# A change to a kernel

A Trainium2 kernel in Tile. Each change is traced through the code before it is run; then its result is given, and at the end why.

## The inputs

From the reference program:

~~~python
D_MODEL = 1024
BATCH = 1
SEQ = 1024
DEPTH = 1
GRID_W = 64
CTX_LEN = 256
HEAD_DIM = 64
N_Q_HEADS = 8
N_KV_HEADS = 2
GROUP = N_Q_HEADS // N_KV_HEADS
WINDOW = 128
BLOCK = 128
ROPE_THETA = 10000.0
N_FOURIER_GROUPS = 4
FOURIER_GROUP_CH = 128
FOURIER_W = N_FOURIER_GROUPS * FOURIER_GROUP_CH
Q_W = N_Q_HEADS * HEAD_DIM
KV_W = N_KV_HEADS * HEAD_DIM
IN_W = Q_W + 2 * KV_W + FOURIER_W + 2 * D_MODEL
D_FF = 2816
CONV_WIDTH = 3
EPS = 1e-6
NEG = -1e30
kernel_name = "hybrid_swa_fnet_convffn_dit_block"
_drawn_inputs = setup_inputs
def setup_inputs(seed: int = 0) -> dict:
    key = jax.random.key(seed)
    ks = jax.random.split(key, 19)
    f32 = jnp.float32
    D = D_MODEL
    def nrm(k, shape, s):
        return jax.random.normal(k, shape, f32) * s
    return {
        'x': nrm(ks[0], (BATCH, SEQ, D), 1.0),
        'c': nrm(ks[1], (BATCH, D), 1.0),
        'ctx': nrm(ks[2], (BATCH, CTX_LEN, D), 1.0),
        'c_ctx': nrm(ks[3], (D,), 1.0),
        'w_mod': nrm(ks[4], (DEPTH, D, 6 * D), 0.5 * D ** -0.5),
        'b_mod': nrm(ks[5], (DEPTH, 6 * D), 0.01),
        'g_pre1': 1.0 + nrm(ks[6], (DEPTH, D), 0.05),
        'g_post1': 1.0 + nrm(ks[7], (DEPTH, D), 0.05),
        'g_pre2': 1.0 + nrm(ks[8], (DEPTH, D), 0.05),
        'g_post2': 1.0 + nrm(ks[9], (DEPTH, D), 0.05),
        'w_in': nrm(ks[10], (DEPTH, D, IN_W), D ** -0.5),
        'sink': nrm(ks[11], (DEPTH, N_Q_HEADS), 0.5),
        'w_pa': nrm(ks[12], (DEPTH, Q_W, D), Q_W ** -0.5),
        'w_pf': nrm(ks[13], (DEPTH, FOURIER_W, D), FOURIER_W ** -0.5),
        'w_out': nrm(ks[14], (DEPTH, D, D), D ** -0.5),
        'w_up': nrm(ks[15], (DEPTH, D, 2 * D_FF), D ** -0.5),
        'conv_w': nrm(ks[16], (DEPTH, CONV_WIDTH, D_FF), CONV_WIDTH ** -0.5),
        'conv_b': nrm(ks[17], (DEPTH, D_FF), 0.01),
        'w_down': nrm(ks[18], (DEPTH, D_FF, D), D_FF ** -0.5),
    }
def setup_inputs(seed=0):
    import zlib
    import numpy as np
    out = dict(_drawn_inputs(seed))
    spreads = {}
    factors = {'b_mod': 3.678,
     'g_pre1': 3.364,
     'g_post1': 3.702,
     'g_pre2': 2.998,
     'g_post2': 3.798,
     'sink': 64.0,
     'conv_b': 28.297}
    for name, (base, spread) in spreads.items():
        noise = np.random.default_rng([zlib.crc32(name.encode()), seed]).standard_normal(out[name].shape)
        drawn = base * np.exp(spread * noise) if base else spread * noise
        out[name] = __import__('jax').numpy.asarray(drawn.astype(out[name].dtype))
    for name, factor in factors.items():
        out[name] = (out[name] * factor).astype(out[name].dtype)
    return out
~~~

## The kernel

This version passes the check below. Parts that the changes do not touch are left out, as marked.

~~~python
import math
from contextlib import ExitStack
import numpy as np
import concourse.bass as bass
import concourse.tile as tile
from concourse import mybir
from concourse._compat import with_exitstack
F = mybir.dt.float32
R = mybir.dt.float32r
AF = mybir.ActivationFunctionType
ALU = mybir.AluOpType
AX = mybir.AxisListType
P = 128
D = 1024
S = 1024
L = 256
NT = S // P
KT = D // P
# ... lines 19 to 30 left out
def block_kernel(ctx: ExitStack, tc: tile.TileContext, t: dict, out: bass.AP, dbg: dict):
    nc = tc.nc
    PSUM = bass.MemoryType.PSUM
    def pool(name, bufs=1, side=None, space=None):
# ... lines 35 to 39 left out
        return tc.alloc_tile_pool(name=name, bufs=bufs, reuse_waits="tile", **kw) if space != bass.MemoryType.DRAM else tc.alloc_tile_pool(name=name, bufs=bufs, space=space)
# ... lines 41 to 45 left out
    def s(name, dtype=F):
        return spool.tile([P, 512], dtype, tag="s", name=name, bufs=40)
# ... lines 48 to 50 left out
    def tt(out, a, b, op, eng=None):
        return (eng or nc.vector).tensor_tensor(out=out, in0=a, in1=b, op=op)
    def add(out, a, b, eng=None):
        return tt(out, a, b, ALU.add, eng)
    def sub(out, a, b, eng=None):
        return tt(out, a, b, ALU.subtract, eng)
    def mul(out, a, b, eng=None):
        return tt(out, a, b, ALU.mult, eng)
    def split(hi, lo, src, lo_eng=None):
        copy(hi, src)
        sub(lo, src, fbits(hi), lo_eng)
    def mm3(ps, a, b, start, stop):
        (ah, al), (bh, bl) = a, b
        nc.tensor.matmul(ps, ah, bh, start=start, stop=False, skip_group_check=True)
        nc.tensor.matmul(ps, ah, bl, start=False, stop=False, skip_group_check=True)
        nc.tensor.matmul(ps, al, bh, start=False, stop=stop, skip_group_check=True)
# ... lines 67 to 72 left out
    ax = const.tile([P, 2, KT], F, name="ax")
    sx = const.tile([P, 2, KT], F, name="sx")
    a2 = const.tile([P, KT], F, name="a2")
    s2 = const.tile([P, KT], F, name="s2")
# ... lines 77 to 85 left out
    def tiny(name, n, bufs=4, dtype=F):
        return small.tile([P, n], dtype, tag=f"ty{n}", name=name, bufs=bufs)
    def rstd_of(parts, name, fill=None):
        v = tiny(f"v{name}", 1, 16)
        add(v, parts[:, 0:1], parts[:, 1:2])
        nc.vector.tensor_scalar(out=v, in0=v, scalar1=1.0 / D, scalar2=EPS, op0=ALU.mult, op1=ALU.add)
# ... lines 92 to 98 left out
        nc.vector.scalar_tensor_tensor(out=n1, in0=r, scalar=v, in1=r, op0=ALU.mult, op1=ALU.mult)
        nc.vector.tensor_scalar(out=n1, in0=n1, scalar1=-0.5, scalar2=1.5, op0=ALU.mult, op1=ALU.add)
# ... lines 101 to 103 left out
    def rstd_steps(parts, name):
        v, sq, r, n1, r2 = (tiny(f"{n}{name}", 1, 16) for n in ("v", "sq", "r", "n1", "r2"))
        def one():
            add(v, parts[:, 0:1], parts[:, 1:2])
            nc.vector.tensor_scalar(out=v, in0=v, scalar1=1.0 / D, scalar2=EPS, op0=ALU.mult, op1=ALU.add)
            nc.scalar.activation(out=sq, in_=v, func=AF.Sqrt)
        def two():
            nc.vector.reciprocal(out=r, in_=sq)
            nc.vector.scalar_tensor_tensor(out=n1, in0=r, scalar=v, in1=r, op0=ALU.mult, op1=ALU.mult)
            nc.vector.tensor_scalar(out=n1, in0=n1, scalar1=-0.5, scalar2=1.5, op0=ALU.mult, op1=ALU.add)
# ... lines 114 to 123 left out
    MOV = {"P1": "B11", "P2": "B21", "P3": "B22", "P4": "T4n", "P5": "T1", "P6": "T2", "P7": "T3"}
    OPS = ("B11", "B21", "T2", "T1", "T3", "T4n", "B22")
    def hb_tiles(hp, ops, n, ta="ha", tb="hb"):
        res = {}
        for o in ops:
            a = [hp.tile([P, 3, 512], R, tag=ta, name=f"{o}a{i}", bufs=n) for i in range(2)]
            b = [hp.tile([P, 1, 512], R, tag=tb, name=f"{o}b{i}", bufs=n) for i in range(2)]
            res[o] = list(zip(a, b))
        return res
    def hb_puts(hb, o, srcs, eng=None):
        for i, ks in ((0, slice(0, 3)), (1, slice(3, 4))):
            for c, src in srcs.items():
                split(*(x[i][:, :, c * P:(c + 1) * P] for x in hb[o]), src.rearrange("p (k n) -> p k n", k=4)[:, ks, :], eng)
    def hb_part(hb, o, cs, k0, k1, eng=None):
        for c, src in cs.items():
            for i, (a, b) in enumerate(((0, 3), (3, 4))):
                a, b = max(a, k0), min(b, k1)
                if a < b:
                    split(*(x[i][:, a - 3 * i:b - 3 * i, c * P:(c + 1) * P] for x in hb[o]),
                          src[:, a * P:b * P].rearrange("p (k n) -> p k n", n=P), eng)
    def moving(hb):
        return {o: [[a[:, 0, :], a[:, 1, :], a[:, 2, :], b[:, 0, :]] for a, b in hb[o]] for o in hb}
    START = [(j, p) for p in ("P1", "P2", "P5", "P6", "P7") for j in range(3)] + [(0, "P4"), (0, "P3")]
    STA = {"P1": "A11", "P2": "A12", "P3": "S4", "P4": "A22", "P5": "S1", "P6": "S2", "P7": "S3"}
    BANK = {"P1": "X", "P6": "X", "P7": "X", "P4": "X", "P5": "Y", "P3": "Y", "P2": "Z"}
    FIRST = {"P1", "P5", "P2"}
    def wino_items(n, start=()):
        items = list(start)
        for i in range(n + 1):
            for p in ("P1", "P2", "P4", "P3", "P6", "P5", "P7"):
                j = i - 1 if p in ("P4", "P3") else i
                if 0 <= j < n and (j, p) not in items:
                    items.append((j, p))
# ... lines 157 to 163 stand in the diff
            ld, _, nm, _, nk = pairs[j]
            parts = ld[p]
            w = nk * P
            if len(parts) == 1:
                st[j][STA[p]] = s(f"r{p}_{nm}")[:, :w]
                load(out=st[j][STA[p]], in_=parts[0])
                return
            if 2 * w <= 512:
                both = s(f"b{p}_{nm}", R)
                st[j][p] = both[:, :w], both[:, w:2 * w]
            else:
                st[j][p] = s(f"h{p}_{nm}", R)[:, :w], s(f"l{p}_{nm}", R)[:, :w]
            for x, src in zip(st[j][p], parts):
                load(out=fbits(x), in_=src)
        def do_load(j, keys=("A11", "A21", "A12", "A22")):
            ld, _, nm, _, nk = pairs[j]
            for k in keys:
                if k not in st[j]:
                    st[j][k] = s(f"{k}_{nm}")[:, :nk * P]
                    ld(k, st[j][k])
        def do_add(j, o):
            d, nm, w = st[j], pairs[j][2], pairs[j][4] * P
            if o in d:
# ... lines 187 to 202 stand in the diff
            nm, w = pairs[j][2], pairs[j][4] * P
            st[j][p] = (s(f"h{p}_{nm}", R)[:, :w], s(f"l{p}_{nm}", R)[:, :w])
            split(*st[j][p], st[j][STA[p]], eng)
            if not ready(j):
                rest(j)
        def rest(j):
            if "P1" in st[j] and "S3" in st[j]:
                do_add(j, "S2")
                if "P2" in st[j]:
                    do_add(j, "S4")
        def do_mm(j, p, ks=None):
            d, (_, _, nm, hb, nk) = st[j], pairs[j]
            b = BANK[p]
# ... lines 216 to 218 left out
            bh, bl = hb[MOV[p]]
            for k in ks or range(nk):
                mm3(d[b], (hi[:, k * P:(k + 1) * P], lo[:, k * P:(k + 1) * P]), (bh[k], bl[k]),
                    p in FIRST and k == 0, k == nk - 1)
        def do_evac(j, p):
            d, ev, nm = st[j], pairs[j][1], pairs[j][2]
            if p in ("P1", "P6", "P7"):
                d["s" + p] = s(f"sn{p}_{nm}")
                copy(d["s" + p], d["X"])
            q = {"P2": (11, "Z", "sP1"), "P3": (12, "Y", "sP6"), "P4": (21, "X", None), "P7": (22, "Y", "sP7")}.get(p)
            return ev(q[0], d[q[1]], d.get(q[2])) if q else None
        def do_hi(j, p):
            if p in st[j] or ("half", p) in st[j]:
                return
            nm, w = pairs[j][2], pairs[j][4] * P
            st[j]["half", p] = (s(f"h{p}_{nm}", R)[:, :w], s(f"l{p}_{nm}", R)[:, :w])
            copy(st[j]["half", p][0], st[j][STA[p]])
        def do_lo(j, p):
            if p in st[j]:
                return
            st[j][p] = hi, lo = st[j].pop(("half", p))
            sub(lo, st[j][STA[p]], fbits(hi))
            if not ready(j):
                rest(j)
        due = {}
        def at_item(k, *fns):
            due.setdefault(k, []).extend(fns)
        def flush(k):
            fns = due.pop(k, [])
# ... lines 248 to 253 left out
        def ahead(k):
            for i in range(k + 1, min(k + 12, m)):
                j, p = items[i]
                if ready(j):
                    if i <= k + (9 if len(pairs[j][0][p]) == 1 else 6) and (j, p) not in seen["l"]:
# ... lines 259 to 263 left out
            for i in range(k + 1, min(k + 6, m)):
                j = items[i][0]
                if not ready(j) and j not in seen["a"]:
                    seen["a"].add(j)
                    do_add(j, "S1")
                    do_add(j, "S3")
                    rest(j)
            for n, fn in ((4, do_lo), (5, do_hi)):
                for i in range(k + 1, min(k + n, m)):
                    if fn is do_lo and ("half", items[i][1]) not in st[items[i][0]] and items[i][1] not in st[items[i][0]]:
                        do_hi(*items[i])
                    fn(*items[i])
        def run2(k0, k1):
            for k in range(k0, k1):
                for h in hooks.get(k, ()):
                    h()
                ahead(k)
                flush(k)
                j, p = items[k]
                do_mm(j, p)
                d, ev, nm = st[j], pairs[j][1], pairs[j][2]
                if p in ("P1", "P6", "P7"):
                    d["s" + p] = s(f"sn{p}_{nm}")
                    copy(d["s" + p], d["X"])
                    if ready(j):
                        at_item(k + 1, lambda ev=ev, q={"P1": 11, "P6": 12, "P7": 22}[p], x=d["s" + p]: ev(q, None, x))
                q = {"P2": (11, "Z", "sP1"), "P3": (12, "Y", "sP6"), "P4": (21, "X", None), "P7": (22, "Y", "sP7")}.get(p)
# ... lines 291 to 294 left out
        m = len(items)
        def lead(k):
            for ahead, what in ((11, "l"), (5, "a"), (3, "c")):
                if 0 <= k + ahead < m:
                    j, p = items[k + ahead]
# ... lines 300 to 304 left out
                    elif j not in seen[what]:
# ... lines 306 to 308 left out
                        else:
                            do_add(j, "S1")
                            do_add(j, "S3")
                            rest(j)
        def main(k):
            do_mm(*items[k])
            with tc.high_priority(offset=300):
                post[k + 1] = do_evac(*items[k])
            after(k)
        def after(k):
# ... lines 319 to 324 left out
        def run(k0, k1):
            for k in range(k0, k1):
                for h in hooks.get(k, ()):
                    h()
                lead(k)
                if k >= 0:
                    main(k)
            if k1 == m:
                after(m)
        def mm(k, ks=None):
            do_mm(*items[k], ks)
        def evac(k, late=False):
            post[k + 1] = do_evac(*items[k])
            if not late:
                after(k)
        def evac2(k):
            do_evac(*items[k])
        if slots:
            return run2, ahead, flush, due, do_load, do_conv, do_add, mm, evac2, st
        return run, lead, main, do_load, do_conv, do_add, mm, evac, after, st
    psA = pool("psA", 1, space=PSUM)
    def ps(name):
        return psA.tile([P, 512], F, tag="ps", name=name, bufs=8)
    for r0 in range(0, VROWS, P):
# ... lines 349 to 351 left out
        pv = ps(f"pv{r0}")
# ... lines 353 to 355 left out
    nc.scalar.activation(out=small.tile([P, 1], F, name="warm"), in_=sv[:, 0:1], func=AF.Sqrt, scale=0.0)
    mul(sv, sv, vec[:, VC:VC + 16])
    hbp = pool("hb1", 1, side="right")
    hb = hb_tiles(hbp, ("B11", "T1"), 4, "ga", "gb")
    misc = pool("miscW", 1, side="left")
    sv32 = misc.tile([P, KT, 32], F, name="sv32")
# ... lines 362 to 368 left out
    def wm_load(k, c0):
        wm = misc.tile([P, 512], F, tag="wm", name=f"wm{c0}_{k}", bufs=6)
# ... lines 371 to 381 left out
    def wm_stage(q):
        for k in range(KT):
            i = q % 2 * 8 + k
            if i == 15:
                a = misc.tile([P, 512], F, tag="wm", name=f"wm{q}", bufs=6)
            else:
                if i % 3 == 0:
                    st_.append(hbp.tile([P, 3, 512], F, tag="ha", name=f"ws{q}{i}", bufs=10))
# ... lines 390 to 400 left out
    def x_norm(tk, fill=()):
# ... lines 402 to 440 left out
    def x_first(tk, ks=range(4), kh=0, eng=None):
# ... lines 442 to 523 left out
    mov = moving(hb)
    def w_in_pair(c1, c2, post, nm):
        return (w_quads(w_in, c1, c2), raw_evac(post, nm), nm, mov, 4)
    def g_pair(j):
        return w_in_pair(GA0 + j * P, GF0 + j * P, post_g(j), f"g{j}")
    pairs = []
    for j in range(6):
        pairs.append(g_pair(j))
        if j == 2:
            pairs.append(w_in_pair(K0, V0, post_kv, "kv"))
        if j in (2, 4):
            pairs.append(w_in_pair(Q0 + (j - 2) * P, Q0 + (j - 1) * P, post_q(j - 2), f"q{j - 2}"))
    pairs += [w_in_pair(F0 + j * P, F0 + (j + 1) * P, post_f(j), f"f{j}") for j in (0, 2)]
    pairs += [g_pair(j) for j in (6, 7)]
    items = wino_items(len(pairs), START)
    hooks = {}
    def at(k, *fns):
        hooks.setdefault(k, []).extend(fns)
    def gate_rows(i, h):
# ... lines 543 to 547 left out
        def done(rows):
            bt, gp = gtr[i, h]
            pg = ps(f"pg{i}{h}")
# ... lines 551 to 557 left out
    def col_vec(w, h):
        def done(rows):
            pc = ps(f"pc{w}{h}")
# ... lines 561 to 565 left out
            else:
                add(a2[:, ks], pc[:, :4], vec[:, VSC2 + h * 4:VSC2 + h * 4 + 4])
                nc.vector.scalar_tensor_tensor(out=a2[:, ks], in0=a2[:, ks], scalar=1.0, in1=vec[:, VG2 + h * 4:VG2 + h * 4 + 4],
                                               op0=ALU.add, op1=ALU.mult)
# ... lines 570 to 574 left out
    def ada_load(g, ks, spare=True):
        for k in ks:
            if k < 6 and spare:
                if k % 3 == 0:
                    st_.append(hbp.tile([P, 3, 512], F, tag="ha", name=f"wa{g}{k}", bufs=10))
# ... lines 580 to 583 left out
    def ada_rows(g, half):
        if half == 0:
            rowp[g] = ps(f"ar{g}")
# ... lines 587 to 601 left out
    for g in (6, 7):
        k0 = 28 + (g - 6) * 10
        for k in range(KT):
# ... lines 605 to 613 left out
    def ctx_norm(i):
        xt = cxt[i]
        ss = tiny(f"css{i}", 2, 8)
        for h in range(2):
            junk = s(f"jc{i}{h}")
            nc.scalar.activation(out=junk, in_=xt[h], func=AF.Square, accum_out=ss[:, h:h + 1])
# ... lines 620 to 622 left out
    def ctx_turn(i):
        for kh, pt in enumerate(transpose8(cxt[i], ps, f"c{i}")):
            for k in range(4):
# ... lines 626 to 630 left out
                if kh == 0:
                    nc.scalar.activation(out=o, in_=pt[:, k * P:(k + 1) * P], func=AF.Identity, scale=a, bias=b)
                else:
                    nc.vector.tensor_scalar(out=o, in0=pt[:, k * P:(k + 1) * P], scalar1=a, scalar2=b, op0=ALU.mult, op1=ALU.add)
    def ctx_split():
        for j in range(4):
            hc[j] = (s(f"hch{j}", R), s(f"hcl{j}", R))
# ... lines 638 to 642 left out
    def fold_group(g):
# ... lines 644 to 649 left out
        sub(tu[:, g:g + 1], pt_[:, o:o + 1], pt_[:, o + 1:o + 2])
        sub(tu2[:, g:g + 1], pt_[:, o + 2:o + 3], pt_[:, o + 3:o + 4])
# ... lines 652 to 654 left out
        sub(fo[:, 1:], f0[:, 1:], f1[:, :0:-1])
# ... lines 656 to 658 left out
        for w, src in enumerate((fe, fo)):
            d = s(f"fd{g}{w}")
            for e, op in enumerate((add, sub) if w == 0 else (sub, add)):
# ... lines 662 to 667 left out
    NI = len(items)
    where = {it: k for k, it in enumerate(items)}
    NP = len(pairs)
# ... lines 671 to 673 left out
    def ctx_kv():
        pkv = [ps(f"pkv{m}") for m in range(2)]
        for j in range(4):
            wh, wl = wkv[j]
            for k in range(2):
                for m in range(2):
                    o = k * 256 + m * P
                    mm3(pkv[m][:, :L], (wh[:, o:o + P], wl[:, o:o + P]), tuple(x[:, k * L:(k + 1) * L] for x in hc[j]),
                        j == 0 and k == 0, j == 3 and k == 1)
        kcs.append(s("kcs", R))
# ... lines 684 to 686 left out
    kx = where[NP - 5, "P1"] - 14
# ... lines 688 to 692 left out
    def late_loads(i):
# ... lines 694 to 703 left out
        elif i == 2:
            for j in range(4):
                wr = wkv[j]
                wkv[j] = (s(f"wkvh{j}", R), s(f"wkvl{j}", R))
                split(*wkv[j], wr)
        elif i == 3:
            for h in range(2):
                vT.append(s(f"vT{h}"))
                load(out=vT[h], in_=v_d[:, h * 512:(h + 1) * 512])
        else:
            for j in range(2):
                dtr[0, j] = s(f"dt0{j}")
# ... lines 716 to 722 stand in the diff
        wm_stage(0)
        wm_stage(1)
        for j in range(3):
            pre(j, ("A11",))
        wm_stage(2)
        wm_stage(3)
        x_load(4)
        x_load(5)
        pre(0, ("A12",))
        x_load(6)
        x_load(7)
        pre(1, ("A12",))
        pre(2, ("A12",))
        for j in range(3):
            pre(j, ("A21", "A22"))
        rope_load()
        hb.update(hb_tiles(hbp, [o for o in OPS if o not in hb], 10))
        mov.update(moving(hb))
        for tk in range(2):
            x_square(tk)
        x_norm(0)
        for tk in range(2, 4):
            x_square(tk)
        for tk in range(2):
# ... lines 747 to 752 left out
        for tk in range(2, 4):
# ... lines 754 to 769 left out
        hb_part(hb, "B11", {c: hraw[c, 0] for c in (0, 2, 1, 3)}, 0, 2)
        mod_rows(1, range(8))
        ada_load(0, range(KT))
        conv(0, "P1")
        mm(0, range(2))
        mod_copy(1)
        conv(1, "P1")
        mod_turn(1)
        mod_vec(1)
        for tk in range(4):
            x_first(tk, (2, 3), 0, alt_(tk))
        mm(1, range(2))
        conv(2, "P1")
        hb_part(hb, "B11", {c: hraw[c, 0] for c in (0, 2, 1, 3)}, 2, 4)
        mm(2, range(2))
        mod_rows(2, range(8))
        ada_load(1, range(KT))
# ... lines 787 to 798 left out
        ada_load(2, range(KT))
        hb_part(hb, "B21", b21, 0, 2)
        conv(0, "P2")
# ... lines 802 to 806 left out
        def turn(tk, kh):
            p_ = ps(f"ptx{tk}{kh}")
# ... lines 809 to 811 left out
        def t1(c, eng=None):
            sub(hraw[c, 0], hraw[c + 4, 0], hraw[c, 0], eng)
        for c in range(4):
            x_second(c, (2, 3), engs[c])
        hb_part(hb, "B21", b21, 2, 4)
        mm(3)
        x_norm(4)
        for tk in (4, 5):
            x_scale(tk, 0, nc.vector)
        conv(1, "P2")
        x_square(6)
        x_square(7)
        for tk in (4, 5):
            turn(tk, 0)
        conv(2, "P2")
        mm(4)
        x_norm(6)
        for tk in (6, 7):
            x_scale(tk, 0, nc.vector)
        for tk in (4, 5):
            x_first(tk, range(4), 0, alt_(tk))
        ada_rows(0, 0)
        for tk in (6, 7):
            turn(tk, 0)
        for tk in (6, 7):
# ... lines 837 to 839 left out
        for c in range(4):
            t1(c)
        sums(0, "S1")
        hb_puts(hb, "T1", {c: hraw[c, 0] for c in range(4)})
        conv(0, "P5")
        ada_copy(0)
        ada_load(3, range(KT))
        for tk in range(4, 8):
# ... lines 848 to 851 left out
        ada_load(4, range(KT))
        for tk in (4, 5):
            turn(tk, 1)
        for j in range(3):
            evac(j)
        for j in range(3, 6):
            evac(j, True)
        sums(1, "S1")
        conv(1, "P5")
        for tk in (4, 5):
            x_first(tk, range(4), 1)
        mm(6)
        for tk in (6, 7):
            turn(tk, 1)
        sums(2, "S1")
        conv(2, "P5")
        for tk in (6, 7):
# ... lines 869 to 871 left out
        for j in range(3):
            sums(j, "S3")
            sums(j, "S2")
        conv(0, "P6")
        mm(8)
        ada_rows(2, 1)
        for c in range(4):
            sub(hraw[c, 0], hraw[c + 4, 1], hraw[c, 0])
        hb_puts(hb, "T2", {c: hraw[c, 0] for c in range(4)})
        ada_copy(2)
        ada_load(5, range(KT))
        ada_rows(3, 0)
        ada_rows(3, 1)
        conv(1, "P6")
        conv(2, "P6")
# ... lines 887 to 889 left out
        for j in range(4, 9):
            after(j)
        evac(9)
        for c in range(4):
            sub(hraw[c + 4, 0], hraw[c + 4, 1], hraw[c + 4, 0])
        mm(10)
        ada_rows(4, 1)
        hb_puts(hb, "T3", {c: hraw[c + 4, 0] for c in range(4)})
        mm(11)
        ada_rows(5, 0)
        for j in range(3):
            conv(j, "P7")
        ada_copy(4)
        evac(10)
        evac(11)
        for c in range(4):
            sub(hraw[c, 0], hraw[c, 1], hraw[c, 0])
        for k in range(-12, 12):
            lead(k)
        mm(12)
        ada_rows(5, 1)
        hb_puts(hb, "T4n", {c: hraw[c, 0] for c in range(4)})
# ... lines 912 to 1052 left out
    class Unit:
# ... lines 1054 to 1091 left out
        def turn(self, j):
# ... lines 1093 to 1095 left out
            self.parts[j] = (m2(f"ph{self.nm}{j}", R), m2(f"pl{self.nm}{j}", R))
# ... lines 1097 to 1118 left out
    def merge_w(w, j, nm, eng=nc.gpsimd, raw=None):
        if raw is None:
            raw = merge_raw(w, j, nm)
        hi, lo = s(f"wh{nm}{j}", R), s(f"wl{nm}{j}", R)
# ... lines 1123 to 1125 left out
    def pf_load(i):
        j, h = divmod(i, 2)
        if j < KT:
# ... lines 1129 to 1132 left out
    def pf_weights(j):
        if j < KT:
            pfw[j] = merge_w(t["w_pf"], j, "pf", raw=pfw[j])
    pfp = {}
    def pf_tile(i, ks):
# ... lines 1138 to 1141 left out
        for k in ks:
            mm3(pfp[i], (hi[:, k * P:(k + 1) * P], lo[:, k * P:(k + 1) * P]), four[k, h], k == 0, k == 3)
# ... lines 1144 to 1147 left out
    def att_split(h, js=range(4)):
        for j in js:
            kv, k = divmod(j, 2)
            ah[j, h] = (s(f"ah{j}{h}", R), s(f"al{j}{h}", R))
# ... lines 1152 to 1178 left out
    PA = ((0, 0), (1, 0), (0, 1), (1, 1)) + tuple((j, h) for j in range(2, KT) for h in range(2))
    pal, msp = {}, {}
# ... lines 1181 to 1184 left out
    def pa_tile(j, h, pp):
        hi, lo = paw[j]
        if (j, h) not in pal:
            pa_load(j, h, so)
        sg, mf = pal[j, h]
        for k in range(4):
            mm3(pp, (hi[:, k * P:(k + 1) * P], lo[:, k * P:(k + 1) * P]), ah[k, h], k == 0, k == 3)
        mul(sg, pp, sg)
        add(mf, mf, sg, nc.gpsimd)
        alloc = (lambda n: s(n, R)) if j < 2 else (lambda n: o2(n, "ms", 24))
        msp[j, h] = (alloc(f"mh{j}{h}"), alloc(f"ml{j}{h}"))
        split(*msp[j, h], mf)
    U = [(b, kv) for b in range(NT) for kv in range(NKV)]
    NU = len(U)
    def unit(i):
        if 0 <= i < NU and isinstance(U[i], tuple):
# ... lines 1201 to 1267 left out
    for i in range(EARLY):
        pa_tile(*PA[i], psB.tile([P, 1024], F, tag="ss", name=f"pa{i}", bufs=2)[:, :512])
    for jh in PA[2:5]:
        pa_load(*jh, s)
    att_split(1, range(2, 4))
    pa_load(*PA[5], s)
    miscA.release()
    psB.release()
    mid.release()
    psC = pool("psC", 1, space=PSUM)
    def ps(name):
        return psC.tile([P, 512], F, tag="ps", name=name, bufs=8)
    hbl = pool("hbl", 1, side="left")
# ... lines 1281 to 1287 stand in the diff
    wo, w0s = {}, []
    def wo_load(k, h):
        raw = s(f"wor{k}{h}")
        load(out=raw, in_=t["w_out"][k * P:(k + 1) * P, h * 512:(h + 1) * 512])
        if h == 0:
            if k == 0:
                w0 = [hbl.tile([P, 3, 512], R, tag="ha", name=f"w0a{i}", bufs=4)[:, j, :] for i in range(4) for j in range(3)]
                w0s.extend(w0 + [hbl.tile([P, 1, 512], R, tag="hb", name=f"w0b{i}", bufs=4)[:, 0, :] for i in range(4)])
            wo[k, h] = (w0s[2 * k], w0s[2 * k + 1])
        else:
            wo[k, h] = (o2(f"woh{k}{h}", "w1", 16), o2(f"wol{k}{h}", "w1", 16))
        split(*wo[k, h], raw)
    for i, (j, h) in enumerate(PA):
        if i % 2 == 0 and 4 <= i // 2 + 4 < KT:
            paw[i // 2 + 4] = merge_w(t["w_pa"], i // 2 + 4, "pa")
# ... lines 1303 to 1321 stand in the diff
            load(out=xr[tk][i], in_=x_in[tk * P:(tk + 1) * P, i * 512:(i + 1) * 512])
    def x1_store(tk):
        for h in range(2):
            store(out=x1_d[tk * P:(tk + 1) * P, h * 512:(h + 1) * 512], in_=xr[tk][h])
    def y_norm(tk, n, fill=()):
        fill = list(fill)
        def between():
            if fill:
                fill.pop(0)()
        ss = ssy[:, tk, 2 * n[0]:2 * n[0] + 2 * len(n)]
        v, sq, r, n1 = (tiny(f"{q}y{tk}{n[0]}", 2, 8)[:, :len(n)] for q in ("v", "sq", "r", "n1"))
        add(v, ss[:, 0::2], ss[:, 1::2])
        nc.vector.tensor_scalar(out=v, in0=v, scalar1=1.0 / D, scalar2=EPS, op0=ALU.mult, op1=ALU.add)
        nc.scalar.activation(out=sq, in_=v, func=AF.Sqrt)
        between()
        nc.vector.reciprocal(out=r, in_=sq)
        mul(n1, r, r)
        mul(n1, n1, v)
        nc.vector.tensor_scalar(out=n1, in0=n1, scalar1=-0.5, scalar2=1.5, op0=ALU.mult, op1=ALU.add)
        mul(r, r, n1)
        for f in fill:
            f()
# ... lines 1344 to 1358 stand in the diff
            h2[tk, kh] = s(f"h2{tk}{kh}")
    def y_affine(tk, kks, eng):
        for kk in kks:
            kh, c = kk // 4, slice(kk % 4 * P, kk % 4 * P + P)
            o, i, a, b = h2[tk, kh][:, c], pt[tk][kh][:, c], a2[:, kk:kk + 1], s2[:, kk:kk + 1]
            if eng is None:
# ... lines 1365 to 1377 stand in the diff
    place = {c0 + k: (c, k) for c, (c0, nk) in enumerate(CH) for k in range(nk)}
    def split_early(c, p):
        return p in ("P1", "P2", "P4") or c == 0
    g_d = {(c, p): [dscr(f"g_d{c}{p}{i}", [NT // 2, P, nk * P]) for i in range(2 if split_early(c, p) else 1)]
           for c, (_, nk) in enumerate(CH) for p in STA}
    kept = {}
    def g_store(f, p, *parts):
        c, k = place[f % HF]
        for d, x in zip(g_d[c, p], parts):
            store(out=d[:, :, k * P:(k + 1) * P].rearrange("m p t -> p m t"), in_=x.rearrange("p (m t) -> p m t", t=P))
    def g_ready(f, p, src):
        hi, lo = s(f"gh{p}{f}", R), s(f"gl{p}{f}", R)
        copy(hi, src)
        return [(1, lambda: sub(lo, src, fbits(hi)) and None), (3, lambda: g_store(f, p, fbits(hi), fbits(lo)))]
    def g_sums(f):
# ... lines 1393 to 1397 left out
        return [(0, step("P5", add, s1, a21, a22)), (0, step("P7", sub, a21, a11, a21)),
                (1, step("P6", sub, a11, s1, a11)), (3, step("P3", sub, a12, a12, a11))]
    def up_pair(i, f):
        gt = {}
        def finish():
            u = ubuf[i % 2]
            cw = [vec[:, VCW + w * NF + f:VCW + w * NF + f + 1] for w in range(3)]
            tb = miscF[0].tile([P, S], F, tag="tb", name=f"tb{f}", bufs=2)
            def scale():
                nc.scalar.activation(out=tb, in_=u[:, 1:1025], func=AF.Identity, scale=cw[1], bias=vec[:, VCB + f:VCB + f + 1])
            def conv():
                nc.vector.scalar_tensor_tensor(out=tb, in0=u[:, 0:1024], scalar=cw[0], in1=tb, op0=ALU.mult, op1=ALU.add)
                nc.vector.scalar_tensor_tensor(out=tb, in0=u[:, 2:1026], scalar=cw[2], in1=tb, op0=ALU.mult, op1=ALU.add)
# ... lines 1411 to 1416 left out
            if f < HF:
                rest = [(4, lambda: g_ready(f, "P1", gt[0]))]
            else:
                rest = [(4, lambda: g_ready(f, "P2", gt[0])), (4, lambda: g_ready(f, "P4", gt[1])), (5, lambda: g_sums(f))]
            scale()
            return [(1, conv), (2, silu), (3, gate)] + rest
# ... lines 1423 to 1447 left out
    def d_place(c, o):
        slot = (c * 7 + OPS.index(o)) % 9
        parts = []
        for i in range(2):
            if slot < 7:
                hp, n = (hbl, 4) if slot < 2 else (hbp, 10)
                a = hp.tile([P, 3, 512], R, tag="ha", name=f"d{o}{c}{i}", bufs=n)
                parts.append([a[:, k, :] for k in range(3)])
            else:
                hp, n = (hbl, 4) if slot == 7 and i == 0 else (hbp, 10)
                parts.append([hp.tile([P, 1, 512], R, tag="hb", name=f"d{o}{c}{i}{k}", bufs=n)[:, 0, :] for k in range(3)])
        dmov[c][o] = parts
    def d_prep(c, jl):
        raw, nk = {}, CH[c][1]
        i0 = pos[jl, "P1"]
# ... lines 1463 to 1468 left out
        def put_low(o, n, k):
            sub(dmov[c][o][1][k], raw[n][k], fbits(dmov[c][o][0][k]))
        def diff(d, a, b, k, eng=None):
            if d not in raw:
                raw[d] = [s(f"d{d}{c}{i}") for i in range(nk)]
            sub(raw[d][k], raw[a][k], raw[b][k], eng)
# ... lines 1475 to 1481 left out
        for k in range(nk):
            split_at(i0 + (1 if first else -4) + k, "B11", "11", k)
            split_at(i0 + (3 if first else -1) + k, "B21", "21", k)
# ... lines 1485 to 1489 left out
            split_at(i0 + (7, 5)[not first] + k, "T1", "11", k)
# ... lines 1491 to 1496 left out
    ssd = small.tile([P, NT, 2], F, tag="ssd", name="ssd")
    x1t = {}
    def y_tile(i, n):
        if len(yd) < 3:
            return s(f"yd{i}{n}")
        return miscD[0].tile([P, 512], F, tag="yd", name=f"yd{i}{n}", bufs=13)
    def d_square(i, n):
        nc.scalar.activation(out=s(f"jd{i}{n}"), in_=yd[i, n], func=AF.Square, accum_out=ssd[:, i, n:n + 1])
    def d_gate(i, n):
        mul(yd[i, n], yd[i, n], G2[n], nc.gpsimd)
    def d_out(i, n, r, y=None):
        nc.vector.scalar_tensor_tensor(out=yd[i, n], in0=yd[i, n] if y is None else y, scalar=r, in1=x1t[i, n], op0=ALU.mult, op1=ALU.add)
# ... lines 1509 to 1514 left out
    def down_pair(c, m):
        last = c == len(CH) - 1
        ld = {p: [d[m] for d in g_d[c, p]] for p in STA}
        half = set()
        def finish(i, n):
            first = i not in half
            half.add(i)
            if not first and m == NT // 2 - 1:
# ... lines 1523 to 1532 left out
        def ev(q, pst, sn):
            i, n = m + NT // 2 * (q // 10 - 1), q % 10 - 1
            if c == 0:
                if pst is not None:
                    yd[i, n] = y_tile(i, n)
                    if sn is None:
                        copy(yd[i, n], pst)
                    else:
                        add(yd[i, n], pst, sn)
                return None
            y = yd[i, n]
            if pst is None:
                add(y, y, sn, nc.gpsimd)
                if last and q == 11:
                    x1_load(m)
                    x1_load(m + NT // 2)
                return None
# ... lines 1550 to 1555 stand in the diff
    pairs = [(w_quads(t["w_up"], f * P, FF + f * P), up_pair(i, f), f"u{f}", mov, 4)
             for i, f in enumerate(f for r in range(HF) for f in (r, r + HF))]
    for c in range(len(CH)):
        for m in range(NT // 2):
            ev, ld = down_pair(c, m)
            pairs.append((ld, ev, f"d{c}{m}", dmov[c], CH[c][1]))
    items = wino_items(len(pairs), START)
    pos = {it: k for k, it in enumerate(items)}
    hooks = {}
    for c in range(len(CH)):
        d_prep(c, NF + 4 * c - 1)
    def swap_misc():
        miscF[0].release()
        miscD.append(pool("miscD", 1, side="left"))
    def load_g2():
        for h in range(2):
            G2.append(s(f"G2{h}"))
# ... lines 1573 to 1660 stand in the diff
            u = miscF[0].tile([P, S + 2], F, tag=f"u{i}", name=f"u{i}")
# ... lines 1662 to 1689 stand in the diff
        evac(8)
        hb_puts(hb, "T3", {c: h2[c + 4, 0] for c in range(4)})
        for j in range(3):
            conv(j, "P7")
# ... lines 1694 to 1700 stand in the diff
        mm(13)
        hb_puts(hb, "T4n", {c: h2[c, 0] for c in range(4)})
        hb_puts(hb, "B22", {c: h2[c + 4, 1] for c in range(4)})
# ... lines 1704 to 1709 stand in the diff
        d_square(i1, 0)
        d_gate(i1, 0)
        flush(M)
        for k in (1, 2):
            flush(M + k)
        assert not due, sorted(due)
        d_square(i0, 1)
        y01 = s("y01")
        mul(y01, yd[i0, 1], G2[1], nc.gpsimd)
        v, sq, r, n1 = (tiny(f"{n}dl", 2, 8) for n in ("v", "sq", "r", "n1"))
        add(v, ssd[:, i0::NT // 2, 0], ssd[:, i0::NT // 2, 1])
        nc.vector.tensor_scalar(out=v, in0=v, scalar1=1.0 / D, scalar2=EPS, op0=ALU.mult, op1=ALU.add)
        nc.scalar.activation(out=sq, in_=v, func=AF.Sqrt)
# ... lines 1723 to 1725 left out
        nc.vector.tensor_scalar(out=n1, in0=n1, scalar1=-0.5, scalar2=1.5, op0=ALU.mult, op1=ALU.add)
        mul(r, r, n1)
        for i, n in ((i1, 1), (i1, 0), (i0, 0), (i0, 1)):
            w = i // (NT // 2)
# ... lines 1730 to 1732 left out
    hbl.release()
# ... lines 1734 to 1773 left out
def _arrays(a):
# ... lines 1775 to 1786 left out
    out.update(_tables())
    return {k: np.ascontiguousarray(v) for k, v in out.items()}
def kernel(**inputs):
    import concourse.bacc as _bacc
    from concourse.bass_utils import run_bass_kernel_spmd as _run
    a = _arrays({k: np.asarray(v) for k, v in inputs.items()})
    nc = _bacc.Bacc("TRN2", target_bir_lowering=False, num_devices=1, dynamic_dma_scratch_size=2048)
    t = {k: nc.dram_tensor(f"in_{k}", v.shape, mybir.dt.from_np(v.dtype), kind="ExternalInput").ap() for k, v in a.items()}
# ... lines 1795 to 1797 left out
    r = _run(nc, [{f"in_{k}": v for k, v in a.items()}], core_ids=[0])
    return r.results[0]["out_0"].reshape(1, S, D)
~~~

## The check

Each version is built for the chip and then run in the instruction-level simulator with its race detector on. The run must end, and the outputs must be finite and agree with the reference within bounds. A version can fail by a data race, a semaphore race, a deadlock, NaN or inf, wrong values, a read of memory that it has not written, or a refusal by the build. The simulator fills memory that was never written with NaN and refuses most reads of bytes that still belong to an earlier tile. Tile gives a tile its slot at its first write; tiles of one tag take their slots in the order in which the code first writes them, while other ready work may be reordered; a deadlock over slots is found when the kernel is built.

## Change 1, to the kernel above

~~~diff
--- before.py
+++ after.py
@@ -157,7 +157,7 @@
         return items
     def wino(pairs, items, psf, hooks, slots=False, seng=None):
         st = [dict() for _ in pairs]
-        seng = seng or nc.gpsimd
+        seng = seng or [nc.gpsimd]
         def ready(j):
             return isinstance(pairs[j][0], dict)
         def do_fetch(j, p):
@@ -187,16 +187,16 @@
                 return
             if o == "S1":
                 d[o] = s(f"{o}_{nm}")[:, :w]
-                add(d[o], d["A21"], d["A22"], seng)
+                add(d[o], d["A21"], d["A22"], seng[0])
             elif o == "S3":
                 d[o] = d["A21"]
-                sub(d[o], d["A11"], d["A21"], seng)
+                sub(d[o], d["A11"], d["A21"], seng[0])
             elif o == "S2":
                 d[o] = d["A11"]
-                sub(d[o], d["S1"], d["A11"], seng)
+                sub(d[o], d["S1"], d["A11"], seng[0])
             else:
                 d[o] = d["A12"]
-                sub(d[o], d["A12"], d["S2"], seng)
+                sub(d[o], d["A12"], d["S2"], seng[0])
         def do_conv(j, p, eng=None):
             if p in st[j]:
                 return
@@ -716,7 +716,7 @@
                 load(out=dtr[0, j], in_=t["dft"][0, j * P:(j + 1) * P, :])
     c128, alt = [], []
     at(NI - 14, lambda: late_loads(0))
-    run, lead, main, pre, conv, sums, mm, evac, after, st = wino(pairs, items, ps, hooks, seng=nc.vector)
+    run, lead, main, pre, conv, sums, mm, evac, after, st = wino(pairs, items, ps, hooks, seng=[nc.vector])
     with tc.manual_schedule():
         for tk in range(4):
             x_load(tk)
@@ -1281,7 +1281,7 @@
     miscO = pool("miscO", 1, side="left")
     G1 = [miscO.tile([P, 512], F, tag=f"G1{h}", name=f"G1{h}") for h in range(2)]
     def so(name):
-        return miscO.tile([P, 512], F, tag="so", name=name, bufs=9)
+        return miscO.tile([P, 512], F, tag="so", name=name, bufs=11)
     ow = pool("ow", 1, side="right")
     def o2(name, tag, n):
         return ow.tile([P, 512], R, tag=tag, name=name, bufs=n)
@@ -1303,19 +1303,19 @@
         if i >= EARLY:
             pa_tile(j, h, ps(f"pa{j}{h}"))
         wo_load(i % KT, i // KT)
-    h2, y0, zn, xr = {}, {}, {}, {}
+    h2, zn, xr = {}, {}, {}
     ssy = small.tile([P, NT + 1, 4], F, tag="ssy", name="ssy")
     yp, ry, pt = {}, {}, {}
     for h in range(2):
         load(out=G1[h], in_=gt_d[0, :, h * 512:(h + 1) * 512])
     def y_mm(tk, h, ks=range(KT)):
         if ks[0] == 0:
-            yp[tk] = ps(f"y{tk}{h}")
+            yp[tk, h] = ps(f"y{tk}{h}")
         ts_ = slice((tk % 4) * P, (tk % 4) * P + P)
         for k in ks:
-            mm3(yp[tk], tuple(x[:, ts_] for x in msp[k, tk // 4]), wo[k, h], k == 0, k == KT - 1)
+            mm3(yp[tk, h], tuple(x[:, ts_] for x in msp[k, tk // 4]), wo[k, h], k == 0, k == KT - 1)
     def y_square(tk, h):
-        nc.scalar.activation(out=so(f"jy{tk}{h}"), in_=yp[tk], func=AF.Square, accum_out=ssy[:, tk, h:h + 1])
+        nc.scalar.activation(out=so(f"jy{tk}{h}"), in_=yp[tk, h], func=AF.Square, accum_out=ssy[:, tk, h:h + 1])
     def xr_load(tk):
         xr[tk] = [so(f"xr{tk}{i}") for i in range(2)]
         for i in range(2):
@@ -1344,15 +1344,18 @@
         for i, q in enumerate(n):
             ry[tk - q, q] = r[:, i:i + 1]
     def y_gate(tk, h):
-        z = s(f"z{tk}{h}")
+        z = so(f"z{tk}{h}")
         zn[tk, h] = z
-        nc.vector.scalar_tensor_tensor(out=z, in0=(y0[tk], yp[tk])[h], scalar=ry[tk, 0], in1=G1[h], op0=ALU.mult, op1=ALU.mult)
+        nc.vector.scalar_tensor_tensor(out=z, in0=yp[tk, h], scalar=ry[tk, 0], in1=G1[h], op0=ALU.mult, op1=ALU.mult)
     def y_res(tk, h, eng):
         add(xr[tk][h], xr[tk][h], zn[tk, h], eng)
     def x_sq(tk, h):
         nc.scalar.activation(out=zn[tk, h], in_=xr[tk][h], func=AF.Square, accum_out=ssy[:, tk + 1, 2 + h:3 + h])
-    def z_scale(tk, h, eng):
-        eng.tensor_scalar(out=zn[tk, h], in0=xr[tk][h], scalar1=ry[tk, 1], scalar2=1.0, op0=ALU.mult, op1=ALU.mult)
+    def z_scale(tk, h, eng=None):
+        if eng is None:
+            nc.scalar.activation(out=zn[tk, h], in_=xr[tk][h], func=AF.Copy, scale=ry[tk, 1])
+        else:
+            eng.tensor_scalar(out=zn[tk, h], in0=xr[tk][h], scalar1=ry[tk, 1], scalar2=1.0, op0=ALU.mult, op1=ALU.mult)
     def y_turn(tk):
         pt[tk] = transpose8([zn[tk, h] for h in range(2)], ps, f"z{tk}")
         for kh in range(2):
@@ -1365,13 +1368,6 @@
                 nc.scalar.activation(out=o, in_=i, func=AF.Identity, scale=a, bias=b)
             else:
                 eng.tensor_scalar(out=o, in0=i, scalar1=a, scalar2=b, op0=ALU.mult, op1=ALU.add)
-    for tk in range(NT):
-        y_mm(tk, 0)
-        y_square(tk, 0)
-        y0[tk] = s(f"y0{tk}")
-        nc.vector.tensor_copy(y0[tk], yp[tk])
-        if tk >= NT - 2:
-            xr_load(tk - NT + 2)
     miscF, ubuf = [], []
     HF = NF // 2
     CH = [(0, HF % 3)] + [(c, 3) for c in range(HF % 3, HF, 3)]
@@ -1550,6 +1546,9 @@
             add(y, y, pst)
             return finish(i, n) if last else None
         return ev, ld
+    for tk in range(2):
+        y_mm(tk, 0)
+        y_square(tk, 0)
     hb = hb_tiles(hbl, ("B11", "B21"), 4)
     mov = moving(hb)
     START = [(j, p) for p, n in (("P1", 3), ("P2", 2), ("P5", 3), ("P6", 3), ("P7", 3)) for j in range(n)] + [(0, "P4"), (0, "P3"), (1, "P4")]
@@ -1573,88 +1572,106 @@
             load(out=G2[h], in_=gt_d[1, :, h * 512:(h + 1) * 512])
     at(pos[NF - 1, "P3"] + 6, swap_misc)
     at(pos[NF + 12, "P1"], load_g2)
-    run, ahead, flush, due, pre, conv, sums, mm, evac, st = wino(pairs, items, ps, hooks, True)
+    seng = [nc.vector]
+    run, ahead, flush, due, pre, conv, sums, mm, evac, st = wino(pairs, items, ps, hooks, True, seng)
     with tc.manual_schedule():
-        for tk in range(NT):
-            last = tk == NT - 1
-            if 1 <= tk < NT - 1:
-                xr_load(tk + 1)
-            if tk >= 2:
-                x1_store(tk - 2)
-            if 2 <= tk < 5:
-                pre(tk - 2, ("A11",))
-            if tk == 5:
-                for j in range(2):
-                    pre(j, ("A12",))
-            if tk >= 6:
-                pre(tk - 6, ("A21", "A22"))
-            y_mm(tk, 1, range(7))
-            if tk >= 2:
-                y_turn(tk - 2)
-            y_mm(tk, 1, range(7, KT))
-            y_square(tk, 1)
-            if tk >= 2:
-                y_affine(tk - 2, range(6, 8), nc.vector)
-            y_norm(tk, (0, 1) if tk else (0,))
-            if tk >= 2:
-                y_affine(tk - 2, range(6), None)
-            if tk:
-                for h in range(2):
-                    z_scale(tk - 1, h, nc.gpsimd)
-            if last:
-                break
+        V = nc.vector
+        def t1(c):
+            sub(h2[c, 0], h2[c + 4, 0], h2[c, 0])
+        def t2(c):
+            sub(h2[c, 0], h2[c + 4, 1], h2[c, 0])
+        def t3(c):
+            sub(h2[c + 4, 0], h2[c + 4, 1], h2[c + 4, 0])
+        def t4(c):
+            sub(h2[c, 0], h2[c, 1], h2[c, 0])
+        def y_new(tk):
             for h in range(2):
                 y_gate(tk, h)
-                y_res(tk, h, nc.vector)
-            if 3 <= tk:
-                hb_puts(hb, "B11", {tk - 3: h2[tk - 3, 0]})
-                hb_puts(hb, "B21", {tk - 3: h2[tk - 3, 1]}, nc.gpsimd)
-            if tk >= 4:
-                conv(tk - 4, "P1")
-            x_sq(tk, 0)
-            x_sq(tk, 1)
+                y_res(tk, h, V)
+                x_sq(tk, h)
+        xr_load(0)
+        for tk in range(6):
+            xr_load(tk + 1)
+            if tk:
+                x1_store(tk - 1)
+            if 1 <= tk < 4:
+                pre(tk - 1, ("A11", "A21"))
+            if 2 <= tk < 4:
+                pre(tk - 2, ("A22",))
+            y_mm(tk, 0)
+            y_square(tk, 0)
+            y_mm(tk, 1, range(6))
+            if tk:
+                y_turn(tk - 1)
+            y_mm(tk, 1, range(6, KT))
+            if tk:
+                y_affine(tk - 1, range(4), V)
+                y_affine(tk - 1, range(4, 8), None)
+            y_square(tk, 1)
+            y_norm(tk, (0,))
+            y_new(tk)
+            y_norm(tk + 1, (1,))
+            for h in range(2):
+                z_scale(tk, h, V)
+            if 2 <= tk < 5:
+                conv(tk - 2, "P1")
+            if 2 <= tk < 4:
+                sums(tk - 2, "S1")
+        xr_load(7)
+        x1_store(5)
+        for j in range(2):
+            pre(j, ("A12",))
+        y_mm(6, 0)
+        y_square(6, 0)
+        y_mm(7, 0, range(6))
+        y_turn(5)
+        y_mm(7, 0, range(6, KT))
+        y_affine(5, range(4), V)
+        y_affine(5, range(4, 8), None)
+        y_square(7, 0)
+        hb_puts(hb, "B11", {c: h2[c, 0] for c in range(4)})
+        y_mm(6, 1)
+        y_square(6, 1)
+        y_norm(6, (0,))
+        y_new(6)
+        y_mm(7, 1)
         ow.release()
         hbp = pool("hb2", 1, side="right")
         hb.update(hb_tiles(hbp, OPS[2:], 10))
         mov.update(moving(hb))
-        def t1(c, eng=None):
-            sub(h2[c, 0], h2[c + 4, 0], h2[c, 0], eng)
-        def t2(c, eng=None):
-            sub(h2[c, 0], h2[c + 4, 1], h2[c, 0], eng)
+        x1_store(6)
+        pre(2, ("A12", "A22"))
+        hb_puts(hb, "B21", {c: h2[c, 1] for c in range(4)})
+        y_square(7, 1)
         mm(0)
-        pre(2, ("A21", "A22"))
-        for h in range(2):
-            y_gate(7, h)
-            y_res(7, h, nc.vector)
-        x_sq(7, 0)
+        y_norm(7, (0, 1), [lambda: t1(0)])
+        z_scale(6, 0)
+        z_scale(6, 1)
+        y_new(7)
         mm(1, range(2))
         y_turn(6)
         mm(1, range(2, 4))
-        t1(0, nc.gpsimd)
-        t1(1, nc.gpsimd)
+        x1_store(7)
+        t1(1)
+        y_norm(8, (1,), [lambda: y_affine(6, (0,), V)])
+        y_affine(6, range(4, 8), None)
+        z_scale(7, 0, V)
+        z_scale(7, 1)
         conv(0, "P2")
-        x_sq(7, 1)
-        y_norm(8, (1,), [lambda: y_affine(6, (4, 5), nc.vector)])
-        for c in range(4):
-            y_affine(6, (c,), None)
-        z_scale(7, 0, nc.vector)
-        z_scale(7, 1, nc.gpsimd)
-        y_affine(6, (6, 7), nc.vector)
-        x1_store(6)
-        x1_store(7)
         conv(1, "P2")
         mm(2)
+        y_affine(6, range(1, 4), V)
+        t1(2)
+        hb_puts(hb, "T1", {0: h2[0, 0], 1: h2[1, 0]})
+        mm(3)
         y_turn(7)
-        mm(3)
-        hb_puts(hb, "T1", {0: h2[0, 0], 1: h2[1, 0]})
-        sums(0, "S1")
-        t1(2, nc.gpsimd)
-        y_affine(7, range(4), None)
-        y_affine(7, range(4, 8), nc.vector)
+        mm(4)
+        y_affine(7, (0, 1), None)
+        y_affine(7, (2, 3), V)
         t1(3)
-        mm(4)
+        hb_puts(hb, "T1", {2: h2[2, 0], 3: h2[3, 0]})
         conv(0, "P5")
-        hb_puts(hb, "T1", {2: h2[2, 0], 3: h2[3, 0]})
+        y_affine(7, range(4, 8), None)
         miscO.release()
         miscF.append(pool("miscF", 1, side="left"))
         for i in range(2):
@@ -1662,28 +1679,27 @@
             nc.gpsimd.memset(u[:, 0:1], 0.0)
             nc.gpsimd.memset(u[:, S + 1:S + 2], 0.0)
             ubuf.append(u)
-        for j in range(1, 3):
-            sums(j, "S1")
         conv(1, "P5")
+        sums(2, "S1")
         conv(2, "P5")
         for j in range(3):
             evac(j)
         mm(5)
+        evac(3)
+        for c in range(4):
+            t2(c)
         for j in range(3):
             sums(j, "S3")
             sums(j, "S2")
-        evac(3)
+        conv(0, "P6")
         mm(6)
         evac(4)
-        for c in range(4):
-            t2(c)
-        conv(0, "P6")
         hb_puts(hb, "T2", {c: h2[c, 0] for c in range(4)})
         mm(7)
         conv(1, "P6")
         conv(2, "P6")
         for c in range(4):
-            sub(h2[c + 4, 0], h2[c + 4, 1], h2[c + 4, 0])
+            t3(c)
         mm(8)
         mm(9)
         mm(10)
@@ -1694,7 +1710,7 @@
         evac(9)
         evac(10)
         for c in range(4):
-            sub(h2[c, 0], h2[c, 1], h2[c, 0], nc.gpsimd)
+            t4(c)
         ahead(10)
         mm(11)
         mm(12)
@@ -1704,6 +1720,7 @@
         for k in range(11, 14):
             ahead(k)
             evac(k)
+        seng[0] = nc.gpsimd
         M = len(items)
         run(14, M)
         i0, i1 = NT // 2 - 1, NT - 1
~~~

### Trace

1. The hunks in order.
 - `seng` in `wino` becomes a one-element list, and `do_add` uses `seng[0]`.
 - The first `wino` call passes `[nc.vector]`.
 - Tag `so` in `miscO` goes from 9 to 11 slots of 2 KiB.
 - `y0` goes, `yp` is keyed `(tk, h)`, and `z` moves from tag `s` to `so`.
 - `y_gate` reads PSUM for both halves. `z_scale` gains an `AF.Copy` form on ScalarE.
 - The eight-trip `y_mm(tk, 0)` pass is removed. A two-trip pass is put before `hb_tiles(hbl, ...)`.
 - The manual schedule is rewritten: `y_mm(tk, 0)` runs inside it, loads, sums, `conv`, `t1` and `t2` are reordered, and `seng[0] = nc.gpsimd` is set before `run`.

2. `seng`. The default is `[nc.gpsimd]`, the first call passes a list, and the last passes `seng` sixth, matching `slots=False, seng=None`. `do_add` indexes at call time, so early sums go to VectorE and those in `run` to GpSimd. All operands are SBUF `s` tiles, legal on both.

3. Repeated work. `y_mm(0, 0)`, `y_mm(1, 0)` and their squares run before the manual block and again in trips 0 and 1. Does the repeat accumulate? `yp[tk, h] = ps(...)` takes a fresh tile and `k == 0` gives `start`, so PSUM restarts. `accum_out=ssy[:, tk, h:h + 1]` is written twice with the same sum. `ssy` has no printed memset, and the old code wrote each column once and read a finite value, so `accum_out` overwrites. The first copies end at `y_square` and are released. The repeated names `y00`, `jy00` resemble `B11a0`, which the code already creates in both `hb1` and `hbl`. The repeat is waste, not a fault.

4. `hbl` slots. `w0s` takes all 4 `ha` and 4 `hb` slots, and `wo[k, 0]` is read by every `y_mm(tk, 0)`. `B11` and `B21` need those slots. Is any `y_mm(., 0)` after `hb_puts(hb, "B11", ...)`? Trips 0..5 cover tk 0..5; then `y_mm(6, 0)`, `y_mm(7, 0, range(6))` and `y_mm(7, 0, range(6, KT))` all precede the put. No cycle.

5. Tag `so`, 11 slots. Per trip: xr 2, jy 1, jy 1, z 2. At `xr_load(tk + 1)` in a middle trip xr[tk-1], xr[tk], z[tk-1] are live: 6, plus 2 is 8. `x1_store(tk - 1)` brings 6, jy makes 7, `y_turn(tk - 1)` drops z, and `y_gate` brings it back to 6.
 Would fixed rotation block, since `xr_load` precedes the store? The old code put `xr_load(tk + 1)` before `x1_store(tk - 2)` with 3 tiles a trip over 9 slots: rotation would have put xr[5] on xr[2], still unstored, yet it built. So slots come from whatever is free.
 Tail: xr5, xr6, xr7 and z5 make 8; after store 5 and turn 5, xr6, xr7, z6 and one jy make 7. Store 6 precedes `y_new(7)`. It fits.

6. PSUM, 8 banks. A loop trip holds yp(tk,0), yp(tk,1) and two `pt`: 4. After the loop y60, y70 and pt5 make 4; then y61, and y71 after gate 6. `mm(0)` gives X0 with y70, y71: 3. After gate 7: X0, X1, pt6: 4; X2: 5. `y_affine(6, range(1, 4), V)` ends pt6: 3. Z0 makes 4, pt7 6, Z1 7; pt7 ends: 5. Y0 makes 6, `evac(3)` drops Z0, Y1 6, `evac(4)` drops Z1, Y2 6. It fits.

7. Tag `s`, 40 slots. `msp` for j < 2 holds 8 at the start.
 - Trip 1: A11, A21 and two h2 make 12. Trip 2: 20. Trip 3 loses msp[.,0] (4) and ends at 24. Trip 4: 28. Trip 5: 30.
 - Two A12 make 32, h2[5] 34; `y_mm(7, 1)` ends 4 msp: 30; `pre(2, ("A12", "A22"))`: 32.
 - `mm(0)`: 30; h2[6]: 32; `mm(1)`: 30; two P2 splits: 34; `mm(2)`: 32; `mm(3)`: 30; h2[7]: 32; `mm(4)`: 30.
 - P5 for 0 and 1: 34; S1_2: 35; P5 for 2: 37; three `snP1`: 40.
 Is that one too many? Composition: h2 16, A tiles 12, S1 3, P5 splits 6, snP1 3, total 40. The old order held this same set there, less A12 of pair 2. `mm(5)` then frees 2. `evac(3)` comes before the sums now, at 38; up to two new tiles would still fit. What `ev` allocates is left out. The S2 sums end three S1 before `conv(0, "P6")` takes 2.

8. Space. `miscO` is 11 + 2 tiles, 13 × 2048 = 26624 bytes. `miscD` later has `yd` with 13 × 2048 = 26624 in that left-hand place, beside `spool`, `hbl` and `hb2`. `hb2` is 10 × 6144 + 10 × 2048 = 81920, and `ow`'s printed tags are (16 + 24) × 2048 = 81920. The new total equals one that already fits.

9. Winograd stationary order. `conv(0, "P1")` in trip 2 follows `pre(0, ("A11", "A21"))` in trip 1; `conv(2, "P1")` in trip 4 follows the load in trip 3. `sums(0, "S1")` in trip 2 follows `pre(0, ("A22",))`; `sums(2, "S1")` follows `pre(2, ("A12", "A22"))`. Could `rest` overwrite A11 early? It demands "S3" in `st`, which appears only at the late `sums(j, "S3")`, after all P1 and P5 splits. Closed.

10. Moving operands. `t1(0)` in the fill of `y_norm(7, ...)` overwrites h2[0,0] after the B11 put, with h2[4,0] ready since trip 5. `t1(2)` follows `y_affine(6, (0,))` and `range(1, 4)`; `t1(3)` follows (0, 1) and (2, 3) of tile 7. `t2` follows both T1 puts and `y_affine(7, range(4, 8), None)`. `t3` follows all `t1` and `t2`, and `t4` the T2 put. Algebra and order hold.

11. Norms. `y_norm(tk + 1, (1,))` reads ssy[tk+1, 2:4], just written by `x_sq(tk)`, and stores `ry[tk, 1]`. `y_norm(7, (0, 1))` reads four columns written by `y_square(7, .)` and `x_sq(6, .)`, giving ry[7,0] and ry[6,1]. `y_norm(8, (1,))` stays within NT + 1 = 9 rows. Each call takes 4 of 8 `ty2` slots and the older `r` ends before a third call. `zn` holds the square's junk until `z_scale` overwrites it, before each `y_turn`.

12. Engines. `y_gate` has one PSUM tensor input, within the Trainium skill's PSUM limit of one for VectorE. `AF.Copy` with `scale=ry[tk, 1]`: the skill's ScalarE page allows a [128,1] scale operand and lists copy as present in every set. Tile 7's bank kh=0 is read by ScalarE for columns 0, 1 and VectorE for 2, 3; that pair can collide on chip, but Tile serialises same-bank pairs of two engines within a tensor.

13. Releases. `ow.release()` follows `y_mm(7, 1)`, last reader of `wo[k, 1]` and msp. `miscO.release()` follows `x1_store(7)`, gate 7 and `y_turn(7)`. `ubuf` exists before `evac(3)`.

14. No fault stands. The riskiest access is the B11 put into `hbl` slots held by w0, closed by `y_mm(7, 0, range(6, KT))` standing before it. Next is the full `s` tag, closed by `mm(5)` following the 40th tile. Residual doubt is the repeated names and unseen allocations in `ev`. The forecast is a pass.

Verdict before the run: it passes the check (chance of passing: 86 in 100).

### Result

The version deadlocked.

~~~text
DeadlockException: Deadlock detected!
Tile w0a1_5821 (needed by I-5866, InstTensorCopy from kernel.py::60) is waiting for a slot of tag 'ha' of pool 'hbl' (bufs=4); all of that tag's slots are held by w0a0_5817, w0a0_5818, w0a0_5819, w0a1_5820.
If the tiles on a line above must be live at the same time, raise bufs= for their tag or give some of them another tag.
  line 1813, in kernel: with tile.TileContext(nc, schedule_with_timeline_sim=True) as tc:
~~~

## Trying a fix

The message says that `w0a1_5821`, first written by the `copy` in `split`, waits for one of 4 `ha` slots held by three `w0a0` tiles and `w0a1_5820`. The comprehension for `w0` calls `hbl.tile` for each `i` and `j`: 12 tiles, not the 4 of step 4, each used for one 512-column slice. `wo[0, 0]` and `wo[1, 0]` fill four slots; the high part of `wo[2, 0]` is the fifth. Before, all eight `y_mm(tk, 0)` stood outside the manual schedule, with eight PSUM banks, so the scheduler could likely finish `k` 0 and 1 for all of them and free slots. The change puts them in fixed order up to `y_mm(7, 0)`, so all `k` must be live together. Four tiles cut in three supply that within the same bytes; `bufs=12` would add 49152 bytes.

~~~diff
--- before.py
+++ after.py
@@ -1292,5 +1292,6 @@
         if h == 0:
             if k == 0:
-                w0 = [hbl.tile([P, 3, 512], R, tag="ha", name=f"w0a{i}", bufs=4)[:, j, :] for i in range(4) for j in range(3)]
+                w0a = [hbl.tile([P, 3, 512], R, tag="ha", name=f"w0a{i}", bufs=4) for i in range(4)]
+                w0 = [a[:, j, :] for a in w0a for j in range(3)]
                 w0s.extend(w0 + [hbl.tile([P, 1, 512], R, tag="hb", name=f"w0b{i}", bufs=4)[:, 0, :] for i in range(4)])
             wo[k, h] = (w0s[2 * k], w0s[2 * k + 1])
~~~

Four `ha` tiles give 12 slices and four `hb` tiles the other 4, so all 16 parts of `wo[k, 0]` stay live without a wait. `B11` and `B21` take the slots after the last `y_mm(7, 0)`. No bytes are added. The remaining risk is a second fault hidden behind this one: tag `s` reaches exactly 40 at the three `snP1` tiles, where the old order held that set less A12 of pair 2; tag `so` and PSUM keep room. Chance of passing: 83 in 100.

The patched version passed the check.

The run confirms that four `ha` tiles in three slices let the whole schedule build, and that no second fault shows in the simulator; the patched version was not run on a chip. The patch cures the fault for the check and keeps all of the change. It gives up only that each slice could free its own slot. The two-trip `y_mm(tk, 0)` pass ahead of the manual schedule is still repeated inside it.

## Why change 1 failed

The check states that a tile takes its slot at its first write. The message lists three tiles named `w0a0`, so each `tile()` call makes a tile of its own, even under a repeated name. A slot comes free only after its tile's last access, here its last reader. In the fixed order the whole of `y_mm(0, 0)` stands before `y_mm(7, 0)`, so a shortage cannot clear itself. The same comprehension stood in the passing kernel, where likely only the freedom to reorder protected it.

On a chip. The build stops while the instructions are being ordered, so no program exists and nothing reaches a chip.

The trace in hindsight. Step 4 went wrong: "`w0s` takes all 4 `ha` and 4 `hb` slots". It took the names `w0a{i}` for the number of tiles and never counted calls: four values of i times three of j. Only the four `hb` tiles matched their slots.

The step then asked only whether `B11` could take slots after the last reader, not whether w0 itself fits, so its "No cycle." is false for tag `ha`. The change removes the eight-trip loop of `y_mm(tk, 0)` from outside the manual schedule, and no step asked what that loop had made possible.

Step 14 repeated step 4's order for the `B11` put as the closing line for the riskiest access; that order holds, but it says nothing of whether w0 fits, and "No fault stands" is false. The `s` and PSUM counts of steps 6 and 7 do not bear on this failure, and the patched version leaves those tags as they were.

To carry over. When a change moves the readers of tiles into a manual schedule, count the tiles of each tag that must be live at the same time in that order, and compare that with `bufs`. Count one tile for each `tile()` call, since a call inside a nested comprehension runs once per inner trip. A tag short of slots may have built only because the reads outside the schedule could be reordered.
